# A change to a kernel

A Trainium2 kernel in raw Bass. Each change is traced through the code before it is run; then its result is given, and at the end why.

## The inputs

From the reference program:

~~~python
D_MODEL = 2048
BATCH = 1
SEQ = 512
DEPTH = 1
N_HEADS_A = 8
HEAD_DIM_A = 128
D_A = N_HEADS_A * HEAD_DIM_A
MOBA_BLOCK = 256
MOBA_TOPK = 3
Q_CHUNK = 32
N_BUCKETS = 32
MAX_DISTANCE = 128
N_HEADS_B = 8
QK_DIM_B = 128
V_DIM_B = 128
D_B_QK = N_HEADS_B * QK_DIM_B
D_B = N_HEADS_B * V_DIM_B
RET_CHUNK = 128
ROT_BASE = 10000.0
D_PLE = 256
EPS = 1e-6
SPLIT_SIZES = (D_A, D_A, D_A, D_A, D_B_QK, D_B_QK, D_B, D_B, D_MODEL, D_MODEL)
D_IN = sum(SPLIT_SIZES)
kernel_name = 'hybrid_moba_retention_gated_block'
_drawn_inputs = setup_inputs
def setup_inputs(seed: int = 0) -> dict:
    key = jax.random.key(seed)
    ks = jax.random.split(key, 13)
    f32 = jnp.float32
    nrm = lambda k, shape, s: jax.random.normal(k, shape, f32) * s
    return {
        'x': nrm(ks[0], (BATCH, SEQ, D_MODEL), 1.0),
        'p': nrm(ks[1], (DEPTH, BATCH, SEQ, D_PLE), 1.0),
        'g_mix': 1.0 + nrm(ks[2], (DEPTH, D_MODEL), 0.02),
        'w_in': nrm(ks[3], (DEPTH, D_MODEL, D_IN), D_MODEL ** -0.5),
        'w_a': nrm(ks[4], (DEPTH, D_A, D_MODEL), D_A ** -0.5),
        'w_b': nrm(ks[5], (DEPTH, D_B, D_MODEL), D_B ** -0.5),
        'w_out': nrm(ks[6], (DEPTH, D_MODEL, D_MODEL), D_MODEL ** -0.5),
        'g_ple': 1.0 + nrm(ks[7], (DEPTH, D_MODEL), 0.02),
        'w_ple_gate': nrm(ks[8], (DEPTH, D_MODEL, D_MODEL), D_MODEL ** -0.5),
        'w_ple_proj': nrm(ks[9], (DEPTH, D_PLE, D_MODEL), D_PLE ** -0.5),
        'rel_bias': nrm(ks[10], (N_BUCKETS, N_HEADS_A), 0.5),
        'g_final': 1.0 + nrm(ks[11], (D_MODEL,), 0.02),
    }
def setup_inputs(seed=0):
    import zlib
    import numpy as np
    out = dict(_drawn_inputs(seed))
    spreads = {}
    factors = {'g_mix': 4.705, 'g_ple': 8.0, 'rel_bias': 3.112, 'g_final': 2.905}
    for name, (base, spread) in spreads.items():
        noise = np.random.default_rng([zlib.crc32(name.encode()), seed]).standard_normal(out[name].shape)
        drawn = base * np.exp(spread * noise) if base else spread * noise
        out[name] = __import__('jax').numpy.asarray(drawn.astype(out[name].dtype))
    for name, factor in factors.items():
        out[name] = (out[name] * factor).astype(out[name].dtype)
    return out
~~~

## The kernel

This version passes the check below. Parts that the changes do not touch are left out, as marked.

~~~python
from contextlib import ExitStack
import numpy as np
import concourse.bass as bass
from concourse import mybir
P = 128
S, D = 512, 2048
NH, DH = 8, 128
D_A = NH * DH
D_PLE = 256
EPS = 1e-6
BUCKETS, MAX_DISTANCE = 32, 128
BLOCK = 256
ROT_BASE = 10000.0
CH = 512
KT = D // P
KY = D_A // P
TT = S // P
NC_ = D // CH
RAW = 8
SPLIT = 4
LEAD = SPLIT - 1
GATES = 4 * D_A * 2
REV = 640
MASK = -1.0e30
BIG = 1.0e38
KP = D_PLE // P
HEAD0 = NC_ * KP
MERGE0 = HEAD0 + 2 * NH * KT
MERGE_STEPS = 2 * (KT + KY)
# ... lines 30 to 32 left out
STEPS = LAST0 + 2 * KT
F32, F32R = mybir.dt.float32, mybir.dt.float32r
ACT = mybir.ActivationFunctionType
ALU = mybir.AluOpType
AX = mybir.AxisListType
COPY = ACT.Copy
# ... lines 39 to 59 left out
def hybrid_block(nc, x, p, g_mix, w_in, w_a, w_b, w_out, g_ple, w_ple_gate, w_ple_proj, rel_bias,
                 g_final, c_onehot, c_mask, c_cos, c_sin, c_decay, c_ident, out):
    x2d = x.rearrange("b s d -> (b s) d")
    p2d = p.rearrange("l b s d -> (l b s) d")
    out2d = out.rearrange("b s d -> (b s) d")
# ... lines 65 to 70 left out
    bias_row = nc.dram_tensor("bias_row", [NH, REV], F32)
    bias_rep = nc.dram_tensor("bias_rep", [NH * P * REV + REV], F32)
    ple_kept = nc.dram_tensor("ple_kept", [S, D], F32)
    top = [(nc.sbuf_base + 31) // 32 * 32]
    def at(name, shape, dt, offset):
        return nc.alloc_sbuf_tensor_at(name, shape, dt, offset=offset)
    def place(name, shape, dt=F32):
        offset = top[0]
        top[0] += (4 * int(np.prod(shape[1:])) + 31) // 32 * 32
        assert top[0] <= nc.sbuf_usable_end, (name, top[0])
        return at(name, shape, dt, offset), offset
    hT_hi, hT_at = place("hT_hi", [P, KT, S], F32R)
    hT_lo, _ = place("hT_lo", [P, KT, S], F32R)
    yT_hi, yT_at = place("yT_hi", [P, KT, S], F32R)
    yT_lo, _ = place("yT_lo", [P, KT, S], F32R)
    raw, _ = place("raw", [P, RAW, CH])
    w_hi, _ = place("w_hi", [P, SPLIT, CH], F32R)
    w_lo, _ = place("w_lo", [P, SPLIT, CH], F32R)
    pT_hi, _ = place("pT_hi", [P, 2, S], F32R)
    pT_lo, _ = place("pT_lo", [P, 2, S], F32R)
    ident, _ = place("ident", [P, P])
    ones, _ = place("ones", [P, P])
    gmix_col, _ = place("gmix_col", [P, KT])
    gple_col, _ = place("gple_col", [P, KT])
    eps_col, _ = place("eps_col", [P, 1])
    sq_x, _ = place("sq_x", [P, TT])
    rms_x, _ = place("rms_x", [P, TT])
    inv_x, _ = place("inv_x", [P, TT])
    sq1, _ = place("sq1", [P, TT, NC_])
    sum1, _ = place("sum1", [P, TT])
    rms1, _ = place("rms1", [P, TT])
    inv1, _ = place("inv1", [P, TT])
    half1, _ = place("half1", [P, TT])
    sq2, _ = place("sq2", [P, TT, NC_])
    sum2, _ = place("sum2", [P, TT])
    rms2, _ = place("rms2", [P, TT])
    inv2, _ = place("inv2", [P, TT])
    warm, _ = place("warm", [P, 2])
    k_sum, _ = place("k_sum", [P, 1])
    k_mean, _ = place("k_mean", [P, 1])
    finite, _ = place("finite", [P, 2])
    cap, _ = place("cap", [P, 2])
    neg_max, _ = place("neg_max", [P, TT])
    row_sum, _ = place("row_sum", [P, TT])
    row_inv, _ = place("row_inv", [P, TT])
    region = top[0]
    KIB = 1024
    assert region + 52 * KIB <= nc.sbuf_usable_end
    x_nat = at("x_nat", [P, TT, D], F32, region)
    p_nat = at("p_nat", [P, TT, D_PLE], F32, yT_at)
# ... lines 121 to 143 left out
    sin_sb = at("sin_sb", [P, S], F32, region + 50 * KIB)
    rot_cos = at("rot_cos", [P, S], F32, region + 16 * KIB)
    rot_sin = at("rot_sin", [P, S], F32, region + 18 * KIB)
    o_rms = at("o_rms", [P, S], F32, region + 20 * KIB)
    probs_hi = at("probs_hi", [P, 10 * P], F32R, region + 22 * KIB)
    probs_lo = at("probs_lo", [P, 10 * P], F32R, region + 27 * KIB)
    o_sq = at("o_sq", [P, S], F32, region + 32 * KIB)
    sq_junk = at("sq_junk", [P, D], F32, yT_at + 16 * KIB)
    ple_out = at("ple_out", [P, TT, D], F32, yT_at + 32 * KIB)
    merged = at("merged", [P, KT, S], F32, region)
    g_tanh = at("g_tanh", [P, 4, S], F32, region + 32 * KIB)
    x_res = at("x_res", [P, TT, D], F32, region)
    junk = at("junk", [P, CH], F32, region + 32 * KIB)
    pg_tanh = at("pg_tanh", [P, TT, CH], F32, region + 32 * KIB)
    ple = at("ple", [P, TT, D], F32, hT_at)
    gfin = at("gfin", [P, D], F32, hT_at + 32 * KIB)
    junk2 = at("junk2", [P, CH], F32, hT_at + 40 * KIB)
    with ExitStack() as ctx:
        bank = [ctx.enter_context(nc.psum_tensor(f"bank{i}", [P, CH], F32)) for i in range(8)]
        def sem(name):
            return ctx.enter_context(nc.semaphore(name))
        ident_landed, p_landed, x_landed = sem("ident_landed"), sem("p_landed"), [sem(f"x_landed{t}") for t in range(TT)]
        small_landed, rel_landed = sem("small_landed"), sem("rel_landed")
        sq_done, rms_done, inv_done, scaled = sem("sq_done"), sem("rms_done"), sem("inv_done"), sem("scaled")
        ones_set = sem("ones_set")
        bias_mm, bias_added, bias_stored, bias_spread = sem("bias_mm"), sem("bias_added"), sem("bias_stored"), sem("bias_spread")
        p_turned, p_hi, p_lo = sem("p_turned"), sem("p_hi"), sem("p_lo")
        x_turned, h_hi, h_lo = sem("x_turned"), sem("h_hi"), sem("h_lo")
# ... lines 172 to 181 left out
        biased, max_ready, exp_done = sem("biased"), sem("max_ready"), sem("exp_done")
        inv_ready, probs_ready = sem("inv_ready"), sem("probs_ready")
        p_turn, pT_hi_ready, pT_lo_ready = sem("p_turn"), sem("pT_hi_ready"), sem("pT_lo_ready")
        zs_ready, table_landed, rot_landed = sem("zs_ready"), sem("table_landed"), sem("rot_landed")
        rot_cos_done, rot_sin_done, rotated = sem("rot_cos_done"), sem("rot_sin_done"), sem("rotated")
        pv_done, osq_ready, mean_done, root_ready = sem("pv_done"), sem("osq_ready"), sem("mean_done"), sem("root_ready")
        oinv_ready, gated, y_ready, y_hi, y_lo = sem("oinv_ready"), sem("gated"), sem("y_ready"), sem("y_hi"), sem("y_lo")
        merged_ready, tanh_ready = sem("merged_ready"), sem("tanh_ready")
        m_hi, m_lo = sem("m_hi"), sem("m_lo")
        xres_landed, x1_sq = sem("xres_landed"), sem("x1_sq")
        ple_stored, ple_landed = sem("ple_stored"), sem("ple_landed")
        x1_turned, hp_hi, hp_lo = sem("x1_turned"), sem("hp_hi"), sem("hp_lo")
        sum1_ready, rms1_ready, inv1_ready, half1_ready = sem("sum1_ready"), sem("rms1_ready"), sem("inv1_ready"), sem("half1_ready")
# ... lines 195 to 197 left out
        out_ready, last_ready, out_stored = sem("out_ready"), sem("last_ready"), sem("out_stored")
        block = ctx.enter_context(nc.Block())
        def wait_sums(eng, j, group, last_step):
            if j < 3:
                eng.wait_ge(acc_done, group * 3 + (j + 1))
            else:
                eng.wait_ge(step_done, last_step + 1)
        def wait_last_sums(eng, t):
            if t % 2 == 0:
                eng.wait_ge(acc_done, 3 * (G_GATE + NC_ - 1) + t // 2 + 1)
            else:
                eng.wait_ge(step_done, LAST0 + (t // 2 + 1) * KT)
        G_HEAD = NC_
        G_MERGE = G_HEAD + 2 * NH
        G_OUT = G_MERGE + 4 * NC_
        G_GATE = G_OUT + NC_
        R_HEAD = NC_
        R_MERGE = R_HEAD + 2 * NH
        R_OUT = R_MERGE + 2 * NC_
        R_GATE = R_OUT + NC_
        def score_at(t):
            return P * (t * (t + 1) // 2)
        def decayed_at(t):
            return P * (t * TT - t * (t - 1) // 2)
        @block.sync
        def _(sp):
            sp.dma_start(ident[:, :], c_ident).then_inc(ident_landed, 16)
            sp.dma_start(p_nat[:, :, :], p2d.rearrange("(t p) d -> p t d", p=P)).then_inc(p_landed, 16)
            def vectors():
                with nc.allow_non_contiguous_dma(reason="two [2048] vectors, once"):
                    sp.dma_start(gmix_col[:, :], g_mix.rearrange("l (c p) -> p (l c)", p=P)).then_inc(small_landed, 16)
                    sp.dma_start(gple_col[:, :], g_ple.rearrange("l (c p) -> p (l c)", p=P)).then_inc(small_landed, 16)
                sp.dma_start(rel_sb[:, :], rel_bias).then_inc(rel_landed, 16)
                sp.dma_start(onehot[:, :], c_onehot).then_inc(rel_landed, 16)
                sp.dma_start(mask_row[:, :], c_mask).then_inc(rel_landed, 16)
            def load(step_mod, step, src, waits=True, pairs=False):
                slot = step_mod % RAW
                if waits:
                    sp.wait_ge(lo_ready, step - (RAW - 1))
                dst = raw[:, slot, :].rearrange("p (t c) -> p t c", c=src.shape[-1])
                if pairs:
                    src = src.rearrange("(c two) t n -> two c (t n)", two=2)
                    dst = raw[:, slot, :]
                sp.dma_start(dst, src).then_inc(raw_landed[slot], 16)
            def head_weights(k, family, h):
                cols = W_in[k * P:(k + 1) * P, family * 4 * D_A:(family + 1) * 4 * D_A]
                return cols.rearrange("p (t c) -> p t c", t=4)[:, :, bass.ds(h * DH, DH)]
            def weights(W, k, n):
                return W[k * P:(k + 1) * P, bass.ds(n * CH, CH)].rearrange("p (t c) -> p t c", t=1)
            for n in range(NC_):
                for k in range(KP):
                    load(KP * n + k, KP * n + k, weights(W_pp, k, n), waits=False)
            for t in range(TT):
                sp.dma_start(x_nat[:, t, :], x2d[t * P:(t + 1) * P, :]).then_inc(x_landed[t], 16)
            vectors()
            for k in range(KT):
                load(k, HEAD0 + k, head_weights(k, 0, 0))
            sp.wait_ge(bias_added, 2)
# ... lines 256 to 260 left out
            def bias_table(h):
                first = bias_rep[bass.ds(h * (P * REV) + (P - 1), P * (REV - 1))]
                return first.rearrange("(i r) -> i r", r=REV - 1)[:, 0:S]
# ... lines 264 to 313 left out
                for k in range(KT):
                    load(k, n * KT + (GATE0 + k), weights(W_pg, k, n))
            for half in range(2):
                for k in range(KT):
                    load(k, LAST0 + half * KT + k, weights(W_pg, k, NC_ - 1))
            for t in range(TT):
                own = D - CH if t < TT - 1 else D - 2 * CH
                sp.wait_ge(out_ready, t + 1)
                sp.dma_start(out2d[t * P:(t + 1) * P, 0:own], x_res[:, t, 0:own]).then_inc(out_stored, 16)
                sp.wait_ge(last_ready, t + 1 + (t == TT - 1))
                sp.dma_start(out2d[t * P:(t + 1) * P, own:], x_res[:, t, own:]).then_inc(out_stored, 16)
            sp.wait_ge(out_stored, 2 * 16 * TT)
        @block.tensor
        def _(pe):
            def passes(acc, st_hi, st_lo, mv_hi, mv_lo, first, last):
                pe.matmul(acc, st_hi, mv_hi, start=first, stop=False)
                pe.matmul(acc, st_hi, mv_lo, start=False, stop=False)
                return pe.matmul(acc, st_lo, mv_hi, start=False, stop=last)
            def parts_ready(step):
                pe.wait_ge(hi_ready, step + 1)
                pe.wait_ge(lo_ready, step + 1)
            def transposed_step(step_mod, step, accs, a_hi, a_lo, first, last, free=None):
                slot = step_mod % SPLIT
                parts_ready(step)
                for j in range(4):
                    if first and free is not None:
                        free(j)
                    hi, lo = w_hi[:, slot, j * P:(j + 1) * P], w_lo[:, slot, j * P:(j + 1) * P]
                    mm = passes(accs[j][:, :], hi, lo, a_hi, a_lo, first, last)
                    if last and j < 3:
                        mm.then_inc(acc_done, 1)
                mm.then_inc(step_done, 1)
            def natural_step(step_mod, step, accs, a_hi, a_lo, first, last, free=None, tiles=range(TT)):
                slot = step_mod % SPLIT
                parts_ready(step)
                for t in tiles:
                    if first and free is not None:
                        free(t)
                    mm = passes(accs[t][:, :], a_hi[:, t * P:(t + 1) * P], a_lo[:, t * P:(t + 1) * P],
                                w_hi[:, slot, :], w_lo[:, slot, :], first, last)
                    if last and t != tiles[-1]:
                        mm.then_inc(acc_done, 1)
                mm.then_inc(step_done, 1)
            low, high = bank[0:4], bank[4:8]
            pe.wait_ge(ident_landed, 16)
            pe.wait_ge(p_landed, 16)
            for c in range(KP):
                for t in range(TT):
                    mm = pe.transpose(bank[6 + c][:, t * P:(t + 1) * P], p_nat[:, t, c * P:(c + 1) * P], ident[:, :])
                mm.then_inc(p_turned, 1)
            for n in range(NC_):
                for k in range(KP):
                    if n == 0:
                        pe.wait_ge(p_hi, k + 1)
                        pe.wait_ge(p_lo, k + 1)
                    step = n * KP + k
                    natural_step(step, step, low, pT_hi[:, k, :], pT_lo[:, k, :], k == 0, k == KP - 1,
                                 lambda t: pe.wait_ge(bank_read[t], n) if n else None)
            pe.wait_ge(rel_landed, 48)
            for i in range(2):
                half = slice(i * REV // 2, (i + 1) * REV // 2)
                pe.matmul(bank[4 + i][0:NH, 0:REV // 2], rel_sb[:, :], onehot[:, half],
                          start=True, stop=True).then_inc(bias_mm, 1)
            def turn_x(c):
                if c >= 4:
                    pe.wait_ge(h_lo, c - 3)
                elif c < 2:
                    pe.wait_ge(bias_added, c + 1)
                for t in range(TT):
                    if c == 0:
                        pe.wait_ge(scaled, t + 1)
                    mm = pe.transpose(high[c % 4][:, t * P:(t + 1) * P], x_nat[:, t, c * P:(c + 1) * P], ident[:, :])
                mm.then_inc(x_turned, 1)
            def values_turned(J):
                pe.wait_ge(bank_read[2], J + (R_HEAD + 1))
                for t in range(TT):
                    mm = pe.transpose(high[3][:, t * P:(t + 1) * P], v_sb[:, t * P:(t + 1) * P], ident[:, :])
                mm.then_inc(v_turned, 1)
# ... lines 392 to 431 left out
            def retention(k, J):
# ... lines 433 to 435 left out
                if k == 4:
# ... lines 437 to 440 left out
                    for kt in range(TT - 1):
                        tile = slice(kt * P, (kt + 1) * P)
                        passes(high[kt][:, 0:S - kt * P], k_hi[:, tile], k_lo[:, tile],
                               q_hi[:, kt * P:], q_lo[:, kt * P:], True, True).then_inc(scores_done, 1)
                    pe.matmul(high[3][:, 0:P], k_sb[:, 3 * P:], q_sb[:, 3 * P:], start=True, stop=True
                              ).then_inc(scores_done, 1)
                if k == 9:
# ... lines 448 to 452 left out
                        a = decayed_at(kt)
                        passes(high[0][:, kt * P:], v_hi[:, kt, :], v_lo[:, kt, :],
                               probs_hi[:, a:a + S - kt * P], probs_lo[:, a:a + S - kt * P], kt == 0, False)
                    pe.matmul(high[0][:, (TT - 1) * P:], v_last[:, :], probs[:, decayed_at(TT - 1):], start=False,
                              stop=True).then_inc(pv_done, 1)
                if k == 11:
                    pe.wait_ge(osq_ready, J - NH + 1)
                    pe.matmul(high[1][:, :], ones[:, :], o_sq[:, :], start=True, stop=True).then_inc(mean_done, 1)
            def head_group(G, job):
                def free(j):
                    pe.wait_ge(bank_read[j], G + R_HEAD)
                for k in range(KT):
                    if isinstance(G, int) and G == 0:
                        pe.wait_ge(h_hi, k + 1)
                        pe.wait_ge(h_lo, k + 1)
                    transposed_step(k, G * KT + (HEAD0 + k), low, hT_hi[:, k, :], hT_lo[:, k, :], k == 0, k == KT - 1,
                                         free)
                    job(k)
# ... lines 471 to 478 left out
            def merge_group(n, base, job):
                def free_low(g):
                    return lambda j: pe.wait_ge(bank_read[j], g)
                def free_high(g, always):
                    return lambda j: pe.wait_ge(merge_read[j], g) if always else None
                for k in range(KT):
                    transposed_step(k, base + k, low, hT_hi[:, k, :], hT_lo[:, k, :], k == 0, k == KT - 1,
# ... lines 486 to 507 left out
            def turn_x1(n, i):
                for t in range(TT):
                    pe.wait_ge(bank_read[t], R_OUT + n + 1)
                if n == 0:
                    pe.wait_ge(merge_read[i], 2 * NC_)
                else:
                    pe.wait_ge(hp_lo, n * 4 + (i - 3))
                for t in range(TT):
                    mm = pe.transpose(high[i][:, t * P:(t + 1) * P],
                                      x_res[:, t, n * CH + i * P:n * CH + (i + 1) * P], ident[:, :])
                mm.then_inc(x1_turned, 1)
            def out_chunk(n, job):
                def free(t):
                    pe.wait_ge(bank_read[t], R_OUT + n)
                for k in range(KT):
                    if isinstance(n, int) and n == 0:
                        pe.wait_ge(m_hi, k + 1)
                        pe.wait_ge(m_lo, k + 1)
                    natural_step(k, n * KT + (OUT0 + k), low, hT_hi[:, k, :], hT_lo[:, k, :],
                                      k == 0, k == KT - 1, free)
                    job(k)
# ... lines 529 to 531 left out
            def gate_chunk(n):
                def free(t):
                    pe.wait_ge(bank_read[t], n + R_GATE)
                for k in range(KT):
                    if isinstance(n, int) and n == 0:
                        pe.wait_ge(hp_hi, k + 1)
                        pe.wait_ge(hp_lo, k + 1)
                    natural_step(k, n * KT + (GATE0 + k), low, yT_hi[:, k, :], yT_lo[:, k, :],
                                 k == 0, k == KT - 1, free)
                    if isinstance(n, int) and n == 0 and k in (3, 6, 9, 12):
                        turn_x1(NC_ - 1, (k - 3) // 3)
# ... lines 543 to 560 left out
        def tile_landed(eng, mod, step):
            use = step // RAW * 16 if isinstance(step, int) else (step - mod) * (16 // RAW)
            eng.wait_ge(raw_landed[mod], use + 16)
        def parts_free(eng, step):
            if not (isinstance(step, int) and step < SPLIT):
                eng.wait_ge(step_done, step - (SPLIT - 1))
        def raw_view(tile, pairs):
            return tile.rearrange("p (j c two) -> p j two c", j=4, two=2) if pairs else tile
        def split_view(tile, pairs):
            return tile.rearrange("p (j two c) -> p j two c", j=4, two=2) if pairs else tile
        @block.scalar
        def _(act):
            def split_hi(mod, step, pairs=False):
                if isinstance(step, int) and step >= STEPS:
                    return
                mod = mod % RAW
                tile_landed(act, mod, step)
                parts_free(act, step)
                act.activation(split_view(w_hi[:, mod % SPLIT, :], pairs), raw_view(raw[:, mod, :], pairs), COPY
                               ).then_inc(hi_ready, 1)
            def x_rms(t):
                act.wait_ge(x_landed[t], 16)
                act.activation(sq_junk[:, :], x_nat[:, t, :], ACT.Square, accum_out=sq_x[:, t:t + 1]).then_inc(sq_done, 1)
                act.wait_ge(sq_done, t + 1)
                act.activation(rms_x[:, t:t + 1], sq_x[:, t:t + 1], ACT.Sqrt, bias=eps_col[:, :], scale=1.0 / D
                               ).then_inc(rms_done, 1)
            for c in range(KP):
                act.wait_ge(p_turned, c + 1)
                act.activation(pT_hi[:, c, :], bank[6 + c][:, :], COPY).then_inc(p_hi, 1)
            for k in range(LEAD):
                split_hi(k, k)
            act.wait_ge(ones_set, 2)
            for n in range(NC_):
                for k in range(KP):
                    step = n * KP + k
                    split_hi(step + LEAD, step + LEAD)
                if n == 1:
                    x_rms(1)
                for t in (0, 1):
                    wait_sums(act, t, n, None)
                    act.activation(ple_out[:, t, n * CH:(n + 1) * CH], bank[t][:, :], COPY, scale=0.5
                                   ).then_inc(bank_read[t], 1)
                if n == 0:
                    x_rms(0)
                if n == 1:
                    x_rms(2)
                if n == 2:
                    x_rms(3)
            for n in range(NC_):
                for t in range(TT):
                    act.wait_ge(bank_read[t], n + 1)
                act.dma_start(ple_kept[:, n * CH:(n + 1) * CH].rearrange("(t p) c -> p t c", p=P),
                              ple_out[:, :, n * CH:(n + 1) * CH]).then_inc(ple_stored, 16)
            def h_part(c):
                act.wait_ge(x_turned, c + 1)
                act.wait_ge(small_landed, 32)
                act.activation(hT_hi[:, c, :], bank[4 + c % 4][:, :], COPY, scale=gmix_col[:, c:c + 1]).then_inc(h_hi, 1)
            def part_hi(src, dst):
                act.activation(dst, src, COPY).then_inc(qk_hi, 1)
            def values_hi(J):
                act.wait_ge(v_turned, J + 1)
                act.activation(v_hi[:, :, :].rearrange("p t d -> p (t d)"), bank[7][:, :], COPY).then_inc(v_hi_ready, 1)
# ... lines 623 to 642 left out
            def y_part(k, J):
                if k == 15:
                    act.wait_ge(y_ready, J + 2)
                    act.activation(yT_hi[:, bass.ds(J, 1), :].rearrange("p j s -> p (j s)"), y32[:, :], COPY).then_inc(y_hi, 1)
            def retention(k, J):
# ... lines 648 to 657 left out
                        act.wait_ge(probs_ready, J * TT + (2 * i + 2))
                        cols = slice(decayed_at(2 * i), decayed_at(2 * i + 2))
                        act.activation(probs_hi[:, cols], probs[:, cols], COPY).then_inc(w_hi_ready, 1)
                if k == 10:
                    act.wait_ge(pv_done, J + 1)
                    act.activation(o_sq[:, :], bank[4][:, :], ACT.Square).then_inc(osq_ready, 1)
                if k == 12:
                    act.wait_ge(mean_done, J - (NH - 1))
                    act.activation(o_rms[:, :], bank[5][:, :], ACT.Sqrt, bias=eps_col[:, :]).then_inc(root_ready, 1)
                y_part(k, J)
            def head_group(G, job, pairs, next_pairs):
                first = isinstance(G, int) and G == 0
                for k in range(KT):
                    split_hi(k + LEAD, G * KT + (HEAD0 + k + LEAD), pairs if k + LEAD < KT else next_pairs)
                    job(k)
                wait_sums(act, 0, G + G_HEAD, None)
                if not first:
                    act.wait_ge(scores_done, G * TT)
                act.activation(q_sb[:, :], bank[0][:, :], COPY, scale=float(DH) ** -0.5).then_inc(bank_read[0], 1)
                wait_sums(act, 2, G + G_HEAD, None)
                if not first:
                    act.wait_ge(v_turned, G)
                act.activation(v_sb[:, :], bank[2][:, :], COPY).then_inc(bank_read[2], 1)
                act.wait_ge(bank_read[3], G + (R_HEAD + 1))
                if not first:
                    act.wait_ge(zs_ready, G)
                act.activation(z_tanh[:, :], z_half[:, :], ACT.Tanh).then_inc(tanh_ready, 1)
# ... lines 685 to 716 left out
            def merged_part(c):
                act.wait_ge(merged_ready, c + 1)
                if c == 0:
                    act.wait_ge(step_done, OUT0 - KY)
                act.activation(hT_hi[:, c, :], merged[:, c, :], COPY, scale=0.5).then_inc(m_hi, 1)
            def hp_part(c):
                act.wait_ge(x1_turned, c + 1)
                act.activation(yT_hi[:, c, :], bank[4 + c % 4][:, :], COPY, scale=gple_col[:, c:c + 1]).then_inc(hp_hi, 1)
            def x1_square(n, t):
                act.wait_ge(bank_read[t], R_OUT + n + 1)
                if n or t:
                    act.wait_ge(x1_sq, n * TT + t)
                act.activation(junk[:, :], x_res[:, t, n * CH:(n + 1) * CH], ACT.Square,
                               accum_out=sq1[:, t, n:n + 1]).then_inc(x1_sq, 1)
# ... lines 731 to 749 left out
            def x2_square(t, n):
                if t or not (isinstance(n, int) and n == 0):
                    act.wait_ge(x2_sq, n * TT + t)
                act.wait_ge(x2_ready, n * TT + (t + 1))
                act.activation(junk2[:, :], x_res[:, t, bass.ds(n * CH, CH)], ACT.Square,
                               accum_out=sq2[:, t, bass.ds(n, 1)]).then_inc(x2_sq, 1)
# ... lines 756 to 782 left out
            def last_tanh(t):
                act.wait_ge(x2_ready, last * TT + t - 3)
                wait_last_sums(act, t)
                act.activation(pg_tanh[:, t, :], bank[t][:, :], ACT.Tanh, scale=half1[:, t:t + 1]
                               ).then_inc(bank_read[t], 1)
            def last_root(t):
                act.wait_ge(sum2_ready, t + 1)
                act.activation(rms2[:, t:t + 1], sum2[:, t:t + 1], ACT.Sqrt, bias=eps_col[:, :], scale=1.0 / D
                               ).then_inc(rms2_ready, 1)
            def last_scale(t):
                act.wait_ge(inv2_ready, t + 1)
                act.wait_ge(x2_scaled, last * TT)
                chunks = slice(0, (last if t < TT - 1 else last - 1) * CH)
                act.activation(x_res[:, t, chunks], x_res[:, t, chunks], COPY, scale=inv2[:, t:t + 1]
                               ).then_inc(out_ready, 1)
            for k in range(KT):
                split_hi(k + LEAD, LAST0 + k + LEAD)
                if k in (1, 4, 7, 10):
                    x2_square(k // 3, last - 1)
# ... lines 802 to 824 left out
        def _(dve):
            def split_lo(mod, step, pairs=False):
                if isinstance(step, int) and step >= STEPS:
                    return
                mod = mod % RAW
                tile_landed(dve, mod, step)
                parts_free(dve, step)
                dve.wait_ge(hi_ready, step + 1)
                dve.tensor_tensor(split_view(w_lo[:, mod % SPLIT, :], pairs), raw_view(raw[:, mod, :], pairs),
                                  split_view(w_hi[:, mod % SPLIT, :].bitcast(F32), pairs),
                                  ALU.subtract).then_inc(lo_ready, 1)
            dve.memset(eps_col[:, :], EPS).then_inc(ones_set, 1)
            dve.memset(ones[:, :], 1.0 / P).then_inc(ones_set, 1)
            dve.memset(k_sum[:, :], 0.0).then_inc(y_ready, 1)
            dve.memset(k_mean[:, :], 0.0).then_inc(rotated, 1)
            def x_scale(t):
                dve.wait_ge(rms_done, t + 1)
                dve.reciprocal(inv_x[:, t:t + 1], rms_x[:, t:t + 1]).then_inc(inv_done, 1)
                dve.wait_ge(inv_done, t + 1)
                dve.tensor_scalar(x_nat[:, t, :], x_nat[:, t, :], inv_x[:, t:t + 1], None, ALU.mult).then_inc(scaled, 1)
            for c in range(KP):
                dve.wait_ge(p_hi, c + 1)
                dve.tensor_tensor(pT_lo[:, c, :], bank[6 + c][:, :], pT_hi[:, c, :].bitcast(F32), ALU.subtract
                                  ).then_inc(p_lo, 1)
            for k in range(LEAD):
                split_lo(k, k)
            for n in range(NC_):
                for k in range(KP):
                    split_lo(n * KP + k + LEAD, n * KP + k + LEAD)
                for t in (2, 3):
                    wait_sums(dve, t, n, n * KP + KP - 1)
                    dve.tensor_scalar(ple_out[:, t, n * CH:(n + 1) * CH], bank[t][:, :], 0.5, None, ALU.mult
                                      ).then_inc(bank_read[t], 1)
                if n == 1:
                    x_scale(0)
                if n == 2:
                    x_scale(1)
                    x_scale(2)
                    x_scale(3)
            for i in range(2):
                half = slice(i * REV // 2, (i + 1) * REV // 2)
                dve.wait_ge(bias_mm, i + 1)
                dve.tensor_tensor(bias_vec[:, half], bank[4 + i][0:NH, 0:REV // 2], mask_row[:, half], ALU.add
                                  ).then_inc(bias_added, 1)
            def h_part(c):
                dve.wait_ge(h_hi, c + 1)
                dve.scalar_tensor_tensor(out=hT_lo[:, c, :], in0=bank[4 + c % 4][:, :], scalar=gmix_col[:, c:c + 1],
                                         in1=hT_hi[:, c, :].bitcast(F32), op0=ALU.mult, op1=ALU.subtract
                                         ).then_inc(h_lo, 1)
            def silu(J):
                dve.wait_ge(tanh_ready, J + 1)
                dve.scalar_tensor_tensor(out=z_half[:, :], in0=z_tanh[:, :], scalar=1.0, in1=z_half[:, :],
                                         op0=ALU.add, op1=ALU.mult).then_inc(zs_ready, 1)
            def part_lo(J, i, src, hi, dst):
                dve.wait_ge(qk_hi, J * 2 + (i + 1))
                dve.tensor_tensor(dst, src, hi.bitcast(F32), ALU.subtract).then_inc(qk_lo, 1)
            def values_lo(J):
                dve.wait_ge(v_hi_ready, J + 1)
                dve.tensor_tensor(v_lo[:, :, :].rearrange("p t d -> p (t d)"), bank[7][:, :],
                                  v_hi[:, :, :].rearrange("p t d -> p (t d)").bitcast(F32), ALU.subtract
                                  ).then_inc(v_lo_ready, 1)
                dve.tensor_copy(v_last[:, :], bank[7][:, (TT - 1) * P:]).then_inc(v_lo_ready, 1)
            def y_part(k, J):
                if k == 15:
                    dve.wait_ge(y_hi, J + 1)
                    dve.tensor_tensor(yT_lo[:, bass.ds(J, 1), :].rearrange("p j s -> p (j s)"), y32[:, :],
                                      yT_hi[:, bass.ds(J, 1), :].rearrange("p j s -> p (j s)").bitcast(F32),
                                      ALU.subtract).then_inc(y_lo, 1)
# ... lines 893 to 948 left out
            def retention(k, J):
# ... lines 950 to 958 left out
                for i, src in enumerate((q_sb, k_sb)):
                    if k == i:
                        dve.wait_ge(bank_read[i], J + (R_HEAD + 1))
                        dve.wait_ge(rotated, b * 2 + (i + 1))
                        dve.tensor_tensor(rot_cos[:, :], src[:, :], cos_sb[:, :], ALU.mult).then_inc(rot_cos_done, 1)
                        for lo, hi in ((0, 64), (64, 0)):
                            dve.tensor_tensor(rot_sin[lo:lo + 64, :], src[hi:hi + 64, :], sin_sb[hi:hi + 64, :], ALU.mult
# ... lines 966 to 976 left out
                for i in range(2):
                    if k == 7 + i:
                        dve.wait_ge(w_hi_ready, b * 2 + (i + 1))
                        cols = slice(decayed_at(2 * i), decayed_at(2 * i + 2))
                        dve.tensor_tensor(probs_lo[:, cols], probs[:, cols], probs_hi[:, cols].bitcast(F32), ALU.subtract
                                          ).then_inc(w_lo_ready, 1)
                if k == 13:
                    dve.wait_ge(root_ready, b + 1)
                    dve.reciprocal(o_rms[:, :], o_rms[:, :]).then_inc(oinv_ready, 1)
                    dve.tensor_tensor(y32[:, :], bank[4][:, :], z_half[:, :], ALU.mult).then_inc(gated, 1)
                    dve.wait_ge(oinv_ready, b + 1)
                    dve.wait_ge(gated, b + 1)
                    dve.tensor_tensor(y32[:, :], y32[:, :], o_rms[:, :], ALU.mult).then_inc(y_ready, 1)
                y_part(k, J)
            def head_group(G, job, pairs, next_pairs):
                first = isinstance(G, int) and G == 0
                for k in range(KT):
                    split_lo(k + LEAD, G * KT + (HEAD0 + k + LEAD), pairs if k + LEAD < KT else next_pairs)
                    job(k)
                wait_sums(dve, 1, G + G_HEAD, None)
                if not first:
                    dve.wait_ge(scores_done, G * TT)
                dve.tensor_copy(k_sb[:, :], bank[1][:, :]).then_inc(bank_read[1], 1)
                wait_sums(dve, 3, G + G_HEAD, G * KT + (HEAD0 + KT - 1))
                dve.tensor_scalar(z_half[:, :], bank[3][:, :], 0.5, None, ALU.mult).then_inc(bank_read[3], 1)
            for c in range(4):
                h_part(c)
# ... lines 1004 to 1038 left out
            def merged_part(c):
                dve.wait_ge(m_hi, c + 1)
                dve.scalar_tensor_tensor(out=hT_lo[:, c, :], in0=merged[:, c, :], scalar=0.5,
                                         in1=hT_hi[:, c, :].bitcast(F32), op0=ALU.mult, op1=ALU.subtract
                                         ).then_inc(m_lo, 1)
            def hp_part(c):
                dve.wait_ge(hp_hi, c + 1)
                dve.scalar_tensor_tensor(out=yT_lo[:, c, :], in0=bank[4 + c % 4][:, :], scalar=gple_col[:, c:c + 1],
                                         in1=yT_hi[:, c, :].bitcast(F32), op0=ALU.mult, op1=ALU.subtract
                                         ).then_inc(hp_lo, 1)
# ... lines 1049 to 1066 left out
            def x2_times_g(t, n):
                dve.wait_ge(x2_sq, n * TT + (t + 1))
                chunk = x_res[:, t, bass.ds(n * CH, CH)]
                dve.tensor_tensor(chunk, chunk, gfin[:, bass.ds(n * CH, CH)], ALU.mult).then_inc(x2_scaled, 1)
            def x2(t, n):
                dve.wait_ge(bank_read[t], n + (R_GATE + 1))
                dve.scalar_tensor_tensor(out=pg_tanh[:, t, :], in0=pg_tanh[:, t, :], scalar=1.0,
                                         in1=ple[:, t, bass.ds(n * CH, CH)], op0=ALU.add, op1=ALU.mult
                                         ).then_inc(pg_added, 1)
                dve.wait_ge(pg_added, n * TT + (t + 1))
                chunk = x_res[:, t, bass.ds(n * CH, CH)]
                dve.tensor_tensor(chunk, chunk, pg_tanh[:, t, :], ALU.add).then_inc(x2_ready, 1)
            def gate_chunk(n):
                first = isinstance(n, int) and n == 0
                for k in range(KT):
                    split_lo(k + LEAD, n * KT + (GATE0 + k + LEAD))
                    if first:
# ... lines 1084 to 1088 left out
                        if k == 8:
                            dve.wait_ge(rms1_ready, 1)
                            dve.reciprocal(inv1[:, :], rms1[:, :]).then_inc(inv1_ready, 1)
                            dve.wait_ge(inv1_ready, 1)
                            dve.tensor_scalar(half1[:, :], inv1[:, :], 0.5, None, ALU.mult).then_inc(half1_ready, 1)
                    else:
                        x2_of_chunk(k, n - 1)
            def x2_of_chunk(k, n):
                if k in (0, 3, 6, 9):
                    x2(k // 3, n)
                if k in (2, 5, 8, 11):
                    x2_times_g(k // 3, n)
# ... lines 1101 to 1106 left out
            def last_sum(t):
                dve.wait_ge(x2_sq, last * TT + t + 1)
                dve.tensor_reduce(sum2[:, t:t + 1], sq2[:, t, :], AX.X, ALU.add).then_inc(sum2_ready, 1)
            def last_inv(t):
                dve.wait_ge(rms2_ready, t + 1)
                dve.reciprocal(inv2[:, t:t + 1], rms2[:, t:t + 1]).then_inc(inv2_ready, 1)
            def last_scale(t):
                dve.wait_ge(inv2_ready, t + 1)
                if t == TT - 1:
                    chunk = x_res[:, t, (last - 1) * CH:last * CH]
                    dve.tensor_scalar(chunk, chunk, inv2[:, t:t + 1], None, ALU.mult).then_inc(last_ready, 1)
                dve.scalar_tensor_tensor(out=x_res[:, t, last * CH:], in0=x_res[:, t, last * CH:], scalar=inv2[:, t:t + 1],
                                         in1=gfin[:, last * CH:], op0=ALU.mult, op1=ALU.mult).then_inc(last_ready, 1)
            for k in range(KT):
                split_lo(k + LEAD, LAST0 + k + LEAD)
                x2_of_chunk(k, last - 1)
            for k in range(KT):
                split_lo(k + LEAD, LAST0 + KT + k + LEAD)
                if k in (1, 2):
# ... lines 1126 to 1141 left out
INPUTS = ["x", "p", "g_mix", "w_in", "w_a", "w_b", "w_out", "g_ple", "w_ple_gate", "w_ple_proj", "rel_bias",
          "g_final"]
def kernel(**inputs):
# ... lines 1145 to 1150 left out
    for name, a in given.items():
        arrays[f"in_{name}"] = a
        args[name] = nc.dram_tensor(f"in_{name}", a.shape, mybir.dt.from_np(a.dtype), kind="ExternalInput").ap()
    out = nc.dram_tensor("out", inputs["x"].shape, F32, kind="ExternalOutput").ap()
# ... lines 1155 to 1158 left out
~~~

## The check

Each version is built for the chip and then run in the instruction-level simulator with its race detector on. The run must end, and the outputs must be finite and agree with the reference within bounds. A version can fail by a data race, a semaphore race, a deadlock, NaN or inf, wrong values, a read of memory that it has not written, or a refusal by the build. The simulator fills memory that was never written with NaN and refuses most reads of bytes that still belong to an earlier tile.

## Change 1, to the kernel above

~~~diff
--- before.py
+++ after.py
@@ -89,7 +89,7 @@
     pT_hi, _ = place("pT_hi", [P, 2, S], F32R)
     pT_lo, _ = place("pT_lo", [P, 2, S], F32R)
     ident, _ = place("ident", [P, P])
-    ones, _ = place("ones", [P, P])
+    ones, _ = place("ones", [P, P], F32R)
     gmix_col, _ = place("gmix_col", [P, KT])
     gple_col, _ = place("gple_col", [P, KT])
     eps_col, _ = place("eps_col", [P, 1])
@@ -147,7 +147,9 @@
     o_rms = at("o_rms", [P, S], F32, region + 20 * KIB)
     probs_hi = at("probs_hi", [P, 10 * P], F32R, region + 22 * KIB)
     probs_lo = at("probs_lo", [P, 10 * P], F32R, region + 27 * KIB)
-    o_sq = at("o_sq", [P, S], F32, region + 32 * KIB)
+    o_sq = at("o_sq", [P, S], F32, region + 38 * KIB)
+    osq_hi = at("osq_hi", [P, S], F32R, region + 32 * KIB)
+    osq_lo = at("osq_lo", [P, S], F32R, region + 34 * KIB)
     sq_junk = at("sq_junk", [P, D], F32, yT_at + 16 * KIB)
     ple_out = at("ple_out", [P, TT, D], F32, yT_at + 32 * KIB)
     merged = at("merged", [P, KT, S], F32, region)
@@ -162,7 +164,7 @@
         bank = [ctx.enter_context(nc.psum_tensor(f"bank{i}", [P, CH], F32)) for i in range(8)]
         def sem(name):
             return ctx.enter_context(nc.semaphore(name))
-        ident_landed, p_landed, x_landed = sem("ident_landed"), sem("p_landed"), [sem(f"x_landed{t}") for t in range(TT)]
+        ident_landed, p_landed, x_landed = sem("ident_landed"), [sem(f"p_landed{c}") for c in range(KP)], [sem(f"x_landed{t}") for t in range(TT)]
         small_landed, rel_landed = sem("small_landed"), sem("rel_landed")
         sq_done, rms_done, inv_done, scaled = sem("sq_done"), sem("rms_done"), sem("inv_done"), sem("scaled")
         ones_set = sem("ones_set")
@@ -185,6 +187,7 @@
         zs_ready, table_landed, rot_landed = sem("zs_ready"), sem("table_landed"), sem("rot_landed")
         rot_cos_done, rot_sin_done, rotated = sem("rot_cos_done"), sem("rot_sin_done"), sem("rotated")
         pv_done, osq_ready, mean_done, root_ready = sem("pv_done"), sem("osq_ready"), sem("mean_done"), sem("root_ready")
+        osq_split = sem("osq_split")
         oinv_ready, gated, y_ready, y_hi, y_lo = sem("oinv_ready"), sem("gated"), sem("y_ready"), sem("y_hi"), sem("y_lo")
         merged_ready, tanh_ready = sem("merged_ready"), sem("tanh_ready")
         m_hi, m_lo = sem("m_hi"), sem("m_lo")
@@ -222,7 +225,6 @@
         @block.sync
         def _(sp):
             sp.dma_start(ident[:, :], c_ident).then_inc(ident_landed, 16)
-            sp.dma_start(p_nat[:, :, :], p2d.rearrange("(t p) d -> p t d", p=P)).then_inc(p_landed, 16)
             def vectors():
                 with nc.allow_non_contiguous_dma(reason="two [2048] vectors, once"):
                     sp.dma_start(gmix_col[:, :], g_mix.rearrange("l (c p) -> p (l c)", p=P)).then_inc(small_landed, 16)
@@ -246,6 +248,9 @@
                 return W[k * P:(k + 1) * P, bass.ds(n * CH, CH)].rearrange("p (t c) -> p t c", t=1)
             for n in range(NC_):
                 for k in range(KP):
+                    if n == 0:
+                        sp.dma_start(p_nat[:, :, k * P:(k + 1) * P],
+                                     p2d[:, k * P:(k + 1) * P].rearrange("(t p) d -> p t d", p=P)).then_inc(p_landed[k], 16)
                     load(KP * n + k, KP * n + k, weights(W_pp, k, n), waits=False)
             for t in range(TT):
                 sp.dma_start(x_nat[:, t, :], x2d[t * P:(t + 1) * P, :]).then_inc(x_landed[t], 16)
@@ -317,11 +322,15 @@
                 for k in range(KT):
                     load(k, LAST0 + half * KT + k, weights(W_pg, k, NC_ - 1))
             for t in range(TT):
-                own = D - CH if t < TT - 1 else D - 2 * CH
-                sp.wait_ge(out_ready, t + 1)
-                sp.dma_start(out2d[t * P:(t + 1) * P, 0:own], x_res[:, t, 0:own]).then_inc(out_stored, 16)
-                sp.wait_ge(last_ready, t + 1 + (t == TT - 1))
-                sp.dma_start(out2d[t * P:(t + 1) * P, own:], x_res[:, t, own:]).then_inc(out_stored, 16)
+                own = D - CH if t < 2 else D - 2 * CH
+                ready = t + 1 if t < 2 else 2 * t
+                for of_act in ((True, False) if t < 2 else (False, True)):
+                    if of_act:
+                        sp.wait_ge(out_ready, t + 1)
+                    else:
+                        sp.wait_ge(last_ready, ready)
+                    part = slice(0, own) if of_act else slice(own, D)
+                    sp.dma_start(out2d[t * P:(t + 1) * P, part], x_res[:, t, part]).then_inc(out_stored, 16)
             sp.wait_ge(out_stored, 2 * 16 * TT)
         @block.tensor
         def _(pe):
@@ -356,8 +365,8 @@
                 mm.then_inc(step_done, 1)
             low, high = bank[0:4], bank[4:8]
             pe.wait_ge(ident_landed, 16)
-            pe.wait_ge(p_landed, 16)
             for c in range(KP):
+                pe.wait_ge(p_landed[c], 16)
                 for t in range(TT):
                     mm = pe.transpose(bank[6 + c][:, t * P:(t + 1) * P], p_nat[:, t, c * P:(c + 1) * P], ident[:, :])
                 mm.then_inc(p_turned, 1)
@@ -456,8 +465,10 @@
                     pe.matmul(high[0][:, (TT - 1) * P:], v_last[:, :], probs[:, decayed_at(TT - 1):], start=False,
                               stop=True).then_inc(pv_done, 1)
                 if k == 11:
-                    pe.wait_ge(osq_ready, J - NH + 1)
-                    pe.matmul(high[1][:, :], ones[:, :], o_sq[:, :], start=True, stop=True).then_inc(mean_done, 1)
+                    pe.wait_ge(osq_ready, (J - NH) * 2 + 2)
+                    pe.wait_ge(osq_split, J - NH + 1)
+                    pe.matmul(high[1][:, :], ones[:, :], osq_hi[:, :], start=True, stop=False)
+                    pe.matmul(high[1][:, :], ones[:, :], osq_lo[:, :], start=False, stop=True).then_inc(mean_done, 1)
             def head_group(G, job):
                 def free(j):
                     pe.wait_ge(bank_read[j], G + R_HEAD)
@@ -585,9 +596,10 @@
                 act.activation(rms_x[:, t:t + 1], sq_x[:, t:t + 1], ACT.Sqrt, bias=eps_col[:, :], scale=1.0 / D
                                ).then_inc(rms_done, 1)
             for c in range(KP):
+                split_hi(c, c)
                 act.wait_ge(p_turned, c + 1)
                 act.activation(pT_hi[:, c, :], bank[6 + c][:, :], COPY).then_inc(p_hi, 1)
-            for k in range(LEAD):
+            for k in range(KP, LEAD):
                 split_hi(k, k)
             act.wait_ge(ones_set, 2)
             for n in range(NC_):
@@ -596,6 +608,8 @@
                     split_hi(step + LEAD, step + LEAD)
                 if n == 1:
                     x_rms(1)
+                if n == 2:
+                    x_rms(3)
                 for t in (0, 1):
                     wait_sums(act, t, n, None)
                     act.activation(ple_out[:, t, n * CH:(n + 1) * CH], bank[t][:, :], COPY, scale=0.5
@@ -604,8 +618,6 @@
                     x_rms(0)
                 if n == 1:
                     x_rms(2)
-                if n == 2:
-                    x_rms(3)
             for n in range(NC_):
                 for t in range(TT):
                     act.wait_ge(bank_read[t], n + 1)
@@ -661,6 +673,7 @@
                 if k == 10:
                     act.wait_ge(pv_done, J + 1)
                     act.activation(o_sq[:, :], bank[4][:, :], ACT.Square).then_inc(osq_ready, 1)
+                    act.activation(osq_hi[:, :], bank[4][:, :], ACT.Square).then_inc(osq_ready, 1)
                 if k == 12:
                     act.wait_ge(mean_done, J - (NH - 1))
                     act.activation(o_rms[:, :], bank[5][:, :], ACT.Sqrt, bias=eps_col[:, :]).then_inc(root_ready, 1)
@@ -792,7 +805,7 @@
             def last_scale(t):
                 act.wait_ge(inv2_ready, t + 1)
                 act.wait_ge(x2_scaled, last * TT)
-                chunks = slice(0, (last if t < TT - 1 else last - 1) * CH)
+                chunks = slice(0, (last if t < 2 else last - 1) * CH)
                 act.activation(x_res[:, t, chunks], x_res[:, t, chunks], COPY, scale=inv2[:, t:t + 1]
                                ).then_inc(out_ready, 1)
             for k in range(KT):
@@ -834,7 +847,7 @@
                                   split_view(w_hi[:, mod % SPLIT, :].bitcast(F32), pairs),
                                   ALU.subtract).then_inc(lo_ready, 1)
             dve.memset(eps_col[:, :], EPS).then_inc(ones_set, 1)
-            dve.memset(ones[:, :], 1.0 / P).then_inc(ones_set, 1)
+            dve.memset(ones[:, :].bitcast(F32), 1.0 / P).then_inc(ones_set, 1)
             dve.memset(k_sum[:, :], 0.0).then_inc(y_ready, 1)
             dve.memset(k_mean[:, :], 0.0).then_inc(rotated, 1)
             def x_scale(t):
@@ -843,24 +856,23 @@
                 dve.wait_ge(inv_done, t + 1)
                 dve.tensor_scalar(x_nat[:, t, :], x_nat[:, t, :], inv_x[:, t:t + 1], None, ALU.mult).then_inc(scaled, 1)
             for c in range(KP):
+                split_lo(c, c)
                 dve.wait_ge(p_hi, c + 1)
                 dve.tensor_tensor(pT_lo[:, c, :], bank[6 + c][:, :], pT_hi[:, c, :].bitcast(F32), ALU.subtract
                                   ).then_inc(p_lo, 1)
-            for k in range(LEAD):
+            for k in range(KP, LEAD):
                 split_lo(k, k)
             for n in range(NC_):
                 for k in range(KP):
                     split_lo(n * KP + k + LEAD, n * KP + k + LEAD)
+                if n in (1, 2):
+                    x_scale(2 * (n - 1))
                 for t in (2, 3):
                     wait_sums(dve, t, n, n * KP + KP - 1)
                     dve.tensor_scalar(ple_out[:, t, n * CH:(n + 1) * CH], bank[t][:, :], 0.5, None, ALU.mult
                                       ).then_inc(bank_read[t], 1)
-                if n == 1:
-                    x_scale(0)
-                if n == 2:
-                    x_scale(1)
-                    x_scale(2)
-                    x_scale(3)
+                if n in (1, 2):
+                    x_scale(2 * n - 1)
             for i in range(2):
                 half = slice(i * REV // 2, (i + 1) * REV // 2)
                 dve.wait_ge(bias_mm, i + 1)
@@ -980,6 +992,10 @@
                         cols = slice(decayed_at(2 * i), decayed_at(2 * i + 2))
                         dve.tensor_tensor(probs_lo[:, cols], probs[:, cols], probs_hi[:, cols].bitcast(F32), ALU.subtract
                                           ).then_inc(w_lo_ready, 1)
+                if k == 10:
+                    dve.wait_ge(osq_ready, b * 2 + 2)
+                    dve.tensor_tensor(osq_lo[:, :], o_sq[:, :], osq_hi[:, :].bitcast(F32), ALU.subtract
+                                      ).then_inc(osq_split, 1)
                 if k == 13:
                     dve.wait_ge(root_ready, b + 1)
                     dve.reciprocal(o_rms[:, :], o_rms[:, :]).then_inc(oinv_ready, 1)
@@ -1112,11 +1128,11 @@
                 dve.reciprocal(inv2[:, t:t + 1], rms2[:, t:t + 1]).then_inc(inv2_ready, 1)
             def last_scale(t):
                 dve.wait_ge(inv2_ready, t + 1)
-                if t == TT - 1:
+                dve.scalar_tensor_tensor(out=x_res[:, t, last * CH:], in0=x_res[:, t, last * CH:], scalar=inv2[:, t:t + 1],
+                                         in1=gfin[:, last * CH:], op0=ALU.mult, op1=ALU.mult).then_inc(last_ready, 1)
+                if t >= 2:
                     chunk = x_res[:, t, (last - 1) * CH:last * CH]
                     dve.tensor_scalar(chunk, chunk, inv2[:, t:t + 1], None, ALU.mult).then_inc(last_ready, 1)
-                dve.scalar_tensor_tensor(out=x_res[:, t, last * CH:], in0=x_res[:, t, last * CH:], scalar=inv2[:, t:t + 1],
-                                         in1=gfin[:, last * CH:], op0=ALU.mult, op1=ALU.mult).then_inc(last_ready, 1)
             for k in range(KT):
                 split_lo(k + LEAD, LAST0 + k + LEAD)
                 x2_of_chunk(k, last - 1)
~~~

### Trace

1. The hunks, in the diff's order:
 - `ones` becomes F32R, with the same bytes.
 - `o_sq` moves from region+32K to region+38K. `osq_hi` (F32R) takes 32K and `osq_lo` (F32R) 34K, 2 KiB each.
 - `p_landed` becomes a list of KP=2 semaphores, and `osq_split` is new.
 - Sync: the one p DMA becomes two column halves, each ahead of `load` 0 and 1.
 - Sync tail: new `own`, `ready` and order of stores for t=2,3.
 - PE: a `p_landed[c]` wait per c. At k==11 the mean becomes two F32R matmuls into bank 5, with waits on `osq_ready` and `osq_split`.
 - ACT: `split_hi(c, c)` moves ahead of each pT part, `x_rms(3)` moves ahead of chunk 2's bank reads, k==10 gets a second Square, and `last_scale` takes fewer columns at t=2.
 - DVE: `ones` memset through a bitcast, `split_lo(c, c)` moved, `x_scale` respread, `osq_lo` made at k==10, and `last_scale` reordered with the extra chunk at t=2 too.

2. Is every byte of p written before PE reads it? DMA k fills `p_nat[:, :, k*P:(k+1)*P]`, shape [128,4,128] on both sides, with 512-byte runs. PE waits `p_landed[c]` for 16 and transposes exactly columns c*P to (c+1)*P for t=0..3. Each semaphore belongs to one DMA, so the full 16 means that half has landed, as the Trainium skill's DMA page requires. The `load` calls still fill slots 0..7 for steps 0..7 in order.

3. Can the moved splits stall the prologue? ACT now runs split 0, p_hi 1, split 1, p_hi 2, split 2. DVE runs lo 0 (hi_ready≥1), p_lo 1 (p_hi≥1), lo 1 (hi_ready≥2), p_lo 2, lo 2. Every wait points at an earlier ACT item. Split 0 needs only `raw_landed[0]`≥16, and `parts_free` is skipped below SPLIT=4. PE's transposes need only DMAs. `range(KP, LEAD)` is {2}, so steps 0,1,2 are split once each, and the loop goes on at 3.

4. Does the new x order match its counts? ACT issues x_rms 0 (end of n=0), 1 (n=1, before the reads), 2 (end of n=1), 3 (n=2, before the reads). `sq_done` waits 1,2,3,4 are met in that order, and each Square follows the preceding wait on `sq_done`, so `sq_junk` is reused safely. DVE: n=1 gives `x_scale(0)` then `x_scale(1)` (2*1-1). n=2 gives `x_scale(2)` then `x_scale(3)`. The counts for `inv_done` and `scaled` run 1..4.

5. Can these form a cycle? At n=1, DVE waits `rms_done`≥1 before reading banks 2,3. ACT produces that at the end of n=0, after acc_done 1 and 2 from chunk 0. At the end of n=1 DVE waits rms_done≥2. ACT reaches x_rms(1) after split_hi 5 and 6, whose `parts_free` asks step_done≥2 and ≥3. Step 2 needs `bank_read[t]`≥1, all given at n=0.
 At n=2, split_lo 8 needs step_done≥5, so step 4, so `bank_read`≥2. DVE gives its two before x_scale(1), and ACT gives its two before x_rms(2). x_scale(2) needs x_rms(2), which is already behind ACT's n=1 reads. x_scale(3) needs x_rms(3), which waits only for `x_landed[3]`, from a sync queue that has not yet reached a waiting load. No cycle closes.

6. Does the squared output keep its order within a head? With b=J-NH, ACT at k==10 waits `pv_done` and increments `osq_ready` twice, to 2b+2. DVE waits `b * 2 + 2`, subtracts in SBUF and increments `osq_split`. PE waits `(J - NH) * 2 + 2` and `J - NH + 1`. For b=0 these are 2 and 1, for b=3 they are 8 and 4, for b=7 they are 16 and 8. `b` itself is set in left-out lines of retention, but the printed `root_ready, b + 1` beside ACT's `mean_done, J - (NH - 1)` agrees with b=J-8.

7. Are the three buffers rewritten too early by the next head? ACT rewrites `o_sq` and `osq_hi` after its earlier k==12 wait on `mean_done`. That mean followed `osq_split`, so DVE's reads and both PE reads are over. DVE rewrites `osq_lo` after its k==13 wait on `root_ready`, which ACT raises after `mean_done`. Both ends are ordered.

8. Is there a bank conflict from the second Square on bank 4? DVE at k==10 reads only SBUF. DVE's `bank[4]` read at k==13 waits `root_ready`, which comes after both Squares on ACT. PE's mean goes to bank 5. The two matmuls use start then stop over the same 512 columns, so the second adds, as the PSUM page says.

9. Could DVE's wait at k==10 block PE before job 9? DVE at k=10 has issued split_lo of step 13. PE steps 10 and 11 need parts 10 and 11, finished at DVE k=7 and 8. PE's job(9) needs `w_lo_ready` from k=7,8. So pv, the Squares, `osq_lo` and PE's k==11 wait follow one another. The loop stays live.

10. Do the new places collide? The printed overlap is `g_tanh` at 32K..40K, slices of 2 KiB: slice 0 on `osq_hi`, 1 on `osq_lo`, 3 on `o_sq`. Its writer in merge_group is left out. A Tanh on ACT issued after the last head's k==12 follows `mean_done`, which covers the reads of all three. `merged` ends at 32K, `probs_lo` at 32K, and `sin_sb` starts at 50K. What lines 121 to 143 place in 34K..36K and 38K..40K is not printed, and no clash can be derived.

11. Are the F32R operands legal and the values kept? Both matmul operands are now F32R. `osq_hi` is written as F32R by ACT, like `w_hi`, and `osq_lo` is written as F32R by DVE, like `w_lo`. `ones` holds 1/128, a power of two, so any rounding of the mantissa leaves it intact. hi+lo restores the square as the other splits do. The memset writes `ones` through a F32 bitcast. The Trainium skill does not say whether a builder checks the producer's dtype here, so this point stays open. The printed code reads `ones` only in this mean.

12. Does the tail cover each output once? ACT scales columns 0..1536 for t=0,1 and 0..1024 for t=2,3, equal to `own`. DVE raises `last_ready` by 1,1,2,2, totals 1,2,4,6. Sync waits 1,2,4,6 (`2 * t` at t=2,3). For t=2 the added `tensor_scalar` covers 1024..1536, which ACT no longer touches. That chunk had its gain applied by `x2_times_g(2, last-1)`, issued earlier on DVE, and DVE's wait on `inv2_ready` is met by a DVE instruction after it. ACT's square of the chunk preceded that gain through `x2_sq`. Sync waits `out_ready` 1..4 in order, and eight stores give the 128 that the last wait asks.

13. Weighing: no printed line yields a missing wait, a cycle or a wrong count. The riskiest new access is PE's read of `osq_lo` beside its reuse by the next head. It is closed by `pe.wait_ge(osq_split, J - NH + 1)` and by DVE's `root_ready` wait at k==13. What remains is the unseen layout around 38K and the build's view of the bitcast memset. The forecast is a pass.

Verdict before the run: it passes the check (chance of passing: 77 in 100).

### Result

The version passed the check.

## Why change 1 passed

A near version failed with a semaphore race:

~~~text
SemaphoreRace: PE (I-1374) waits for semaphore $101 p_landed >= 16, which can be met by SP (I-131) (incremented it to 16) and also by SP (I-133) (incremented it to 32): on hardware the wait may pass after either.
~~~

From that version to this one (the hunks that bear on the fault; 3 others are left out):

~~~diff
--- before.py
+++ after.py
@@ -165,5 +165,5 @@
         def sem(name):
             return ctx.enter_context(nc.semaphore(name))
-        ident_landed, p_landed, x_landed = sem("ident_landed"), sem("p_landed"), [sem(f"x_landed{t}") for t in range(TT)]
+        ident_landed, p_landed, x_landed = sem("ident_landed"), [sem(f"p_landed{c}") for c in range(KP)], [sem(f"x_landed{t}") for t in range(TT)]
         small_landed, rel_landed = sem("small_landed"), sem("rel_landed")
         sq_done, rms_done, inv_done, scaled = sem("sq_done"), sem("rms_done"), sem("inv_done"), sem("scaled")
@@ -250,5 +251,5 @@
                     if n == 0:
                         sp.dma_start(p_nat[:, :, k * P:(k + 1) * P],
-                                     p2d[:, k * P:(k + 1) * P].rearrange("(t p) d -> p t d", p=P)).then_inc(p_landed, 16)
+                                     p2d[:, k * P:(k + 1) * P].rearrange("(t p) d -> p t d", p=P)).then_inc(p_landed[k], 16)
                     load(KP * n + k, KP * n + k, weights(W_pp, k, n), waits=False)
             for t in range(TT):
@@ -366,5 +367,5 @@
             pe.wait_ge(ident_landed, 16)
             for c in range(KP):
-                pe.wait_ge(p_landed, 16 * (c + 1))
+                pe.wait_ge(p_landed[c], 16)
                 for t in range(TT):
                     mm = pe.transpose(bank[6 + c][:, t * P:(t + 1) * P], p_nat[:, t, c * P:(c + 1) * P], ident[:, :])
~~~

The easiest place to break was the p load, now two DMAs where one stood. In the near version both incremented a single `p_landed`, and PE waited `pe.wait_ge(p_landed, 16 * (c + 1))`. The message names PE's wait for 16, which SP (I-131) can meet and also SP (I-133). These are the two column-half loads, the only DMAs in the printed code that increment `p_landed`.

The deciding rule is in the message and the Trainium skill's DMA page: a DMA posts its increment in parts as its engines finish, and two DMAs in flight on one semaphore can fill each other's count. A count of 16 therefore need not mean that columns 0..128 have landed, so on a chip the transpose could read stale bytes (not run).

This version gives each half its own semaphore, `.then_inc(p_landed[k], 16)` and `pe.wait_ge(p_landed[c], 16)`, so only one DMA can meet each wait. The kernel before the change was protected by having a single p DMA and a single wait for 16.

The new square parts also hold: both `osq_ready` increments come from ACT, DVE alone raises `osq_split`, and PE waits for both before its two matmuls. The wait on `mean_done` guards ACT's rewrites, and the wait on `root_ready` guards DVE's.

The trace in hindsight. The forecast was right. Step 2 decided it: each `p_landed[c]` belongs to one DMA, exactly the point that the near version broke.

Step 3 is false at "Every wait points at an earlier ACT item": `split_lo` also waits on `raw_landed` through `tile_landed`, and ACT itself waits on PE's `p_turned`. Step 5 is false at "waits only for `x_landed[3]`": `x_rms` also waits `sq_done` ≥ 4, met by its own Square. Step 10 is false at "The printed overlap is `g_tanh`": the printed `junk` (32K..34K) lies on `osq_hi`, and the printed `pg_tanh` (32K..40K) lies on all three buffers; the printed writes of `junk` belong to the x1 squares and those of `pg_tanh` to the gate chunks, after the heads.

Steps 6, 9 and 10 rested partly on left-out lines. The pass settles, for the build and simulator, step 11's bitcast memset and step 10's layout doubt; neither was run on a chip.

To carry over. When one DMA is split into several so that a consumer can start on the first part, check that each wait for a part has a semaphore that only that part's DMA increments, or that every increment the wait does not count is ordered after the wait or after the increments that it counts.
